# A change to a kernel

A Trainium2 kernel in raw Bass. Each change is traced through the code before it is run; then its result is given, and at the end why.

## The inputs

From the reference program:

~~~python
D_MODEL = 2048
BATCH = 1
SEQ = 256
DEPTH = 1
DEC_BATCH = 8
DEC_SEQ = 4
PAST_LEN = 1024
PAGE_SIZE = 128
HEAD_DIM = 64
MIX_A = D_MODEL // 2
H_A = MIX_A // HEAD_DIM
DIL_GROUPS = ((128, 1), (512, 4), (2048, 16))
WIN_MAX = 2048
N_BUCKETS = 32
MAX_DISTANCE = 2048
MIX_B = D_MODEL - MIX_A
H_B = 4
DV_B = MIX_B // H_B
DK_B = DV_B // 2
KEY_B = H_B * DK_B
GATE_RANK = 16
GATE_TAU = 16.0
GLA_CHUNK = 16
D_FF = ((8 * D_MODEL // 3 + 255) // 256) * 256
CONV_W = 3
EPS = 1e-6
ATTN_SCALE = HEAD_DIM ** -0.5
SPLIT_SIZES = (MIX_A, MIX_A, MIX_A, KEY_B, KEY_B, MIX_B, MIX_B, GATE_RANK)
IN_COLS = sum(SPLIT_SIZES)
kernel_name = 'hybrid_dilated_gla_convffn_step'
_drawn_inputs = setup_inputs
def setup_inputs(seed: int = 0) -> dict:
    key = jax.random.key(seed)
    ks = jax.random.split(key, 25)
    nrm = lambda i, shape, scale: scale * jax.random.normal(ks[i], shape, jnp.float32)
    gain = lambda i, shape: 1.0 + nrm(i, shape, 0.05)
    wbuf = min(WIN_MAX, PAST_LEN)
    return {
        'x_prompt': nrm(0, (BATCH, SEQ, D_MODEL), 1.0),
        'x_sample': nrm(1, (DEC_BATCH, DEC_SEQ, D_MODEL), 1.0),
        'cache_k_win': nrm(2, (DEPTH, DEC_BATCH, wbuf, H_A, HEAD_DIM), 1.0),
        'cache_v_win': nrm(3, (DEPTH, DEC_BATCH, wbuf, H_A, HEAD_DIM), 1.0),
        'state_gla': nrm(4, (DEPTH, DEC_BATCH, H_B, DK_B, DV_B), 1.0),
        'state_conv': nrm(5, (DEPTH, DEC_BATCH, CONV_W - 1, D_FF), 1.0),
        'c_prompt': nrm(6, (BATCH, D_MODEL), 1.0),
        'c_sample': nrm(7, (DEC_BATCH, D_MODEL), 1.0),
        'rel_bias': nrm(8, (N_BUCKETS, H_A), 0.5),
        'norm1_g': gain(9, (DEPTH, D_MODEL)),
        'norm2_g': gain(10, (DEPTH, D_MODEL)),
        'w_ada': nrm(11, (DEPTH, D_MODEL, 6 * D_MODEL), 0.5 * D_MODEL ** -0.5),
        'b_ada': nrm(12, (DEPTH, 6 * D_MODEL), 0.02),
        'w_in': nrm(13, (DEPTH, D_MODEL, IN_COLS), D_MODEL ** -0.5),
        'q_norm_g': gain(14, (DEPTH, HEAD_DIM)),
        'k_norm_g': gain(15, (DEPTH, HEAD_DIM)),
        'w_gate2': nrm(16, (DEPTH, GATE_RANK, KEY_B), GATE_RANK ** -0.5),
        'b_gate2': nrm(17, (DEPTH, KEY_B), 0.1),
        'a_out_g': gain(18, (DEPTH, HEAD_DIM)),
        'gla_out_g': gain(19, (DEPTH, DV_B)),
        'w_out': nrm(20, (DEPTH, D_MODEL, D_MODEL), D_MODEL ** -0.5),
        'w_up': nrm(21, (DEPTH, D_MODEL, 2 * D_FF), D_MODEL ** -0.5),
        'conv_w': nrm(22, (DEPTH, CONV_W, D_FF), CONV_W ** -0.5),
        'conv_b': nrm(23, (DEPTH, D_FF), 0.02),
        'w_down': nrm(24, (DEPTH, D_FF, D_MODEL), D_FF ** -0.5),
    }
def setup_inputs(seed=0):
    import zlib
    import numpy as np
    out = dict(_drawn_inputs(seed))
    spreads = {}
    factors = {'q_norm_g': 5.875, 'a_out_g': 5.344, 'gla_out_g': 8.0, 'conv_b': 27.297}
    for name, (base, spread) in spreads.items():
        noise = np.random.default_rng([zlib.crc32(name.encode()), seed]).standard_normal(out[name].shape)
        drawn = base * np.exp(spread * noise) if base else spread * noise
        out[name] = __import__('jax').numpy.asarray(drawn.astype(out[name].dtype))
    for name, factor in factors.items():
        out[name] = (out[name] * factor).astype(out[name].dtype)
    return out
~~~

## The kernel

This version passes the check below. Parts that the changes do not touch are left out, as marked.

~~~python
import math
from contextlib import ExitStack
import concourse.bass as bass
import numpy as np
from concourse import mybir
F32 = mybir.dt.float32
F32R = mybir.dt.float32r
ACT = mybir.ActivationFunctionType
ALU = mybir.AluOpType
AX_X = mybir.AxisListType.X
P = 128
D = 2048
SEQ = 256
NB, TS = 8, 4
NS = NB * TS
TOK = SEQ + NS
ROW = 320
# ... lines 18 to 36 left out
BUFS, CHUNK = 4, 1024
# ... lines 38 to 41 left out
CK = FAR + PAST // 2
KT = CK // P
# ... lines 44 to 58 left out
def constants():
    parts = []
# ... lines 61 to 94 left out
    rows = np.concatenate([prompt.reshape(-1, D), sample.reshape(-1, D)], 0)
    return np.ascontiguousarray(rows.reshape(-1, KD, P).transpose(2, 1, 0))
def vector_columns(v):
    rows = [v[n].reshape(-1, P) for n in ("norm1_g", "norm2_g", "b_ada")]
# ... lines 99 to 122 left out
    last = k[:, :, 4].transpose(0, 3, 6, 5, 1, 4, 2)
    return np.ascontiguousarray(np.concatenate([last.reshape(NB // 2, 2, P, 1024), near.reshape(NB // 2, 8, P, 1024)], 1))
def value_units(cache):
    v = cache[0][:, POSITIONS].reshape(NB // 2, 2, KT, P, 1024).transpose(0, 2, 1, 3, 4)
    return np.ascontiguousarray(v.reshape(NB // 2, 2 * KT, P, 1024))
# ... lines 128 to 135 left out
        self.sem, self.names, self.at = sem, names, 0
    def step(self, name):
        assert self.names[self.at] == name, (self.names[self.at], name)
        self.at = (self.at + 1) % len(self.names)
        return self.sem, 1
    def upto(self, name, turn=0):
        return self.sem, (turn + 1) * len(self.names) + self.names.index(name) + 1
def build(nc, a, o, bias_rows):
    ctx = ExitStack()
    with ctx:
        def sb(name, shape):
            return ctx.enter_context(nc.sbuf_tensor(name, shape, F32))
        def sem(name):
            return ctx.enter_context(nc.semaphore(name))
        def sbr(name, shape, within=ctx):
            return within.enter_context(nc.sbuf_tensor(name, shape, F32R))
        with ExitStack() as parts:
            parts.enter_context(nc.sbuf_tensor("before_v_parts", [P, 2560], F32))
            v_parts = sbr("v_parts", [P, DV], parts)[:, :]
        ring = sb("ring", [P, SLOTS, SLOT])
        xT = sb("xT", [P, KD, TOK])
        with ExitStack() as parts:
# ... lines 158 to 164 stand in the diff
        c32 = sb("c32", [P, KD, 32])
# ... lines 166 to 180 stand in the diff
            hlo = sbr("hlo", [P, KD, ROW], parts)[:, :, 0:TOK]
            whi = sbr("whi", [P, BUFS, CHUNK], parts)
            wlo = sbr("wlo", [P, BUFS, CHUNK], parts)
        rows_hi_lo = sb("rows_hi_lo", [P, 2 * KD * ROW])
        weights_hi_lo = sb("weights_hi_lo", [P, 2 * BUFS * CHUNK])
        ps = ctx.enter_context(nc.psum_tensor("ps", [P, 8, 512], F32))
        def cview(name, rows=P):
# ... lines 188 to 190 left out
        causal, causal_s, own_batch = cview("causal"), cview("causal_s", NS), cview("own_batch")
        sum_groups = cview("sum_groups")
        projf = proj[:, :, :].rearrange("p n c -> p (n c)")
        open_rows = [projf[:, c:c + 2048].rearrange("p (k c) -> p k c", k=4) for c in (4608, 6656)]
        cond = projf[:, 8704:8704 + KD * NC9].rearrange("p (k c) -> p k c", k=KD)
        c0, cn = CONST_LAYOUT["hot_p"][0], CONST_LAYOUT["mult_s"]
        temp = projf[:, 4608:4608 + cn[0] + cn[1] - c0]
# ... lines 198 to 200 left out
        relb = projf[:, 11300:11316]
        rel_rows = projf[:, 11328:11456]
        sq1 = [projf[:, t:t + 2 * TOK].rearrange("p (n c) -> p n c", n=2) for t in (8864, 9440, 10016, 10592, 11520, 12096)]
        sq1[4:4] = [work[:, t:t + 2 * TOK].rearrange("p (n c) -> p n c", n=2) for t in (0, 944)]
        sq2 = [work[:, t:t + 2 * TOK].rearrange("p (n c) -> p n c", n=2) for t in (0, 944)]
        lead_rows = [ring[:, :, 2048:2560], projf[:, 40 * TOK:40 * TOK + 2048].rearrange("p (k c) -> p k c", k=4)]
# ... lines 207 to 215 stand in the diff
        pr0 = 24 * TOK
        sqqk, prob = scratch(44 * TOK, 2, TOK), scratch(pr0, 2, 384)
        rsqk, probT = scratch(46 * TOK, 2, TOK), scratch(pr0 + 768, 2, 384)
        qkst = scratch(pr0 + 1536, 2, TOK)
        q_back = qkst[:, 0, :]
# ... lines 221 to 229 stand in the diff
            return s0[:, b // 2, b % 2, :]
        zb, ex, rso = work[:, 0:288], work[:, 288:576], work[:, 576:864]
        keep_g = work[:, 864:1152]
        qe, ke = work[:, 1152:1184], work[:, 1184:1216]
        attS = work[0:NS, 1216:1248]
        cumz = projf[:, 1152:1441]
        qp = projf[:, 1442:1698]
        ki = [projf[:, t:t + 256] for t in (1698, 1954, 6304, 6560)]
        att_rows = projf[:, 1698:2082]
        rb = projf[:, 2210:2219]
        dec = projf[:, 2220:2228]
        vbr = projf[:, 3456:4224].rearrange("p (t c) -> p t c", t=3)
        attT = projf[:, 4224:4608]
        kd = projf[:, 5760:6048]
        stp = projf[:, 6048:6304]
# ... lines 245 to 249 left out
        sqo = projf[:, 12544:13120].rearrange("p (j c) -> p j c", j=2)
        kdr = projf[:, 13120:13504].rearrange("p (t c) -> p t c", t=3)
        glrT = projf[:, 13504:13792]
        wg2 = qkS
        actT = projf[:, 0:KF * TOK].rearrange("p (n c) -> p n c", n=KF)
        tail = projf[:, KF * TOK:48 * TOK]
        gate_rows = projf[:, KD * TOK:KD * TOK + 4 * D].rearrange("p (l c) -> p l c", l=4)
        GW = 2 + SEQ + NB * 6
        gpad = work[:, 0:4 * GW].rearrange("p (n c) -> p n c", n=4)
# ... lines 259 to 267 stand in the diff
        gate_in = [sem(f"gate_slab_in{s}") for s in range(4)]
        lead_in = [sem(f"lead_slab_in{s}") for s in range(2)]
        first_in = [sem(f"first_slab_in{s}") for s in range(4)]
        fill_c, fill_warm = sem("condition_zeroed"), sem("warm_rows_filled")
        open_in = [sem(f"opening_slab_in{s}") for s in range(2)]
# ... lines 273 to 277 left out
        used = sem("chunks_used")
# ... lines 279 to 283 left out
        con_in, c_in, vec_in, rel_in, temp_in, gates_in, vrow_in = (
            sem(n) for n in ("con_in", "c_in", "vec_in", "rel_in", "temp_in", "gates_in", "vrow_in"))
# ... lines 286 to 288 left out
        k_out, v_out = sem("new_keys_out"), sem("v_rows_out")
# ... lines 290 to 295 left out
        PT_ = st("prep_tensor", "bias_p", "bias_s")
        PV_ = st("prep_vector", "zero_rel", "rel_rows", "bias_p", "bias_s0", "bias_s")
# ... lines 298 to 317 left out
        TT = st("pair_tensor", "v_rows", "scores", "probT", "out")
# ... lines 319 to 324 left out
        SO = st("sample_output_tensor", "probT", *(f"t{t}" for t in range(KT)), "v", "oT")
# ... lines 326 to 331 left out
        BV = st("late_ada_vector", "mod0", "mod1")
# ... lines 333 to 338 left out
        RG = st("gla_gated", "o")
# ... lines 340 to 350 left out
        FZ = st("first_fills", "keep", "zero_qd", "zero")
# ... lines 352 to 354 left out
        CH_IN, CH_OUT, CH_UP, CH_DOWN = 0, 96, 128, 304
# ... lines 356 to 426 left out
        LATE_AT = [24 + r // 2 * 4 for r in range(32)]
# ... lines 428 to 459 left out
        def late(name, G):
            return f"{name}{G % 2}", G // 2
        def head_pair(i, j):
            return 4 * (j // 2) + 2 * (i % 2) + j % 2
        def up_chunk(i, j):
# ... lines 465 to 475 stand in the diff
            return bass.AP(v.tensor, v.offset, [list(v.ap[0]), [apart, 2], [1, 512]])
        def unit_landed(x):
            return unit_in[x % HOMES], 16 * (x // HOMES + 1)
        def key_place(g, n):
            return 20 * g + (n + 2) % 10
# ... lines 481 to 484 left out
        block = ctx.enter_context(nc.Block())
        @block.sync
        def _(sp):
# ... lines 488 to 517 left out
            def out_half(w):
                n, c = out_chunk(2 * w)
                sp.wait_ge(lo_done, CH_OUT + 2 * w - 2)
                half_load(w_out, c // 2, n, out_slab(w)[0])
            def last_load(z):
                src = w_ada[:, z % KD, D * LATE_CHUNKS[2 + z // KD]:D * LATE_CHUNKS[2 + z // KD] + D]
                spare, at, _ = last_home(z)
                if z >= 4 and z not in (KD + 2, KD + 5):
                    sp.wait_ge(raw_used, RAW_OUT + z - (5 if z in (KD + 3, KD + 4) else 4) + 1)
                if spare:
                    sp.dma_start(gate_rows[:, at, :], src).then_inc(gate_in[at], 16)
                else:
                    sp.dma_start(ring[:, at, 0:D], src).then_inc(full[at], 16)
# ... lines 531 to 559 left out
            ada_load(10)
            sp.wait_ge(*NT[0].upto("s7"))
            ada_load(11)
            lead_load(4)
            lead_load(5)
            def unit_used(x):
# ... lines 566 to 585 stand in the diff
                src = a["cache_k_win"][g, k] if k < 10 else a["cache_v_win"][g, k - 10]
                sp.dma_start(unit_home(x), src.rearrange("p (h c) -> p h c", h=2)).then_inc(unit_in[x % HOMES], 16)
            def cache_loads(lo, hi):
                for x in range(lo, hi):
                    cache_load(x)
            asks = [(2 * w - 5.3, in_load, w) for w in range(4, 48)]
# ... lines 592 to 621 stand in the diff
            for _, ask, which in sorted(ends, key=lambda ask: ask[0]):
                ask(which)
            half = D_FF // 256
            columns = [0, half, 1, half + 1]
            for s in (0, 2):
                sp.wait_ge(lo_done, CH_UP - 2 + s)
# ... lines 628 to 631 left out
            for z in range(22, 26):
                last_load(z)
# ... lines 634 to 636 left out
            last_load(26)
            last_load(27)
# ... lines 639 to 642 left out
            last_load(28)
            last_load(29)
            half_loads(w_up, columns, CH_UP + 16, range(1, 3))
            last_load(30)
            last_load(31)
# ... lines 648 to 662 left out
        def _(pool):
# ... lines 664 to 673 left out
            pool.dma_start(gates[:, :], a["gates"]).then_inc(gates_in, 16)
# ... lines 675 to 689 left out
            with pool.Fori(0, PAIRS // 2) as i:
                for j in range(2):
# ... lines 692 to 700 left out
                    pool.dma_start(o["new_k"][bass.ds(p, 1)].rearrange("a p c -> p (a c)"), qkst[:, 1]).then_inc(k_out, 16)
                    pool.wait_ge(*TV.upto("vrows", p))
                    pool.sem_inc(pool_turns, 1)
                    cols = bass.ds(p * P, P)
                    vo = o["new_v_p"].rearrange("(t s) c -> s t c", s=P)
                    pool.dma_start(vo[:, :, cols], vrows).then_inc(v_out, 16)
                    pool.dma_start(o["new_v_s"][:, cols], vrows_s).then_inc(v_out, 16)
# ... lines 708 to 714 stand in the diff
            pool.wait_ge(*FV.upto("last", 10))
            pool.dma_start(o["new_conv"], last_taps).then_inc(conv_out, 16)
            for i in range(4):
                for h in range(2 if i < 3 else 1):
                    pool.wait_ge(*DV_.upto(f"u{h}", i))
# ... lines 720 to 722 left out
        def _(pe):
            mm, turn = nc.tensor.matmul, nc.tensor.transpose
            for s_ in (PT_, *NT, AT, BT, GT, TS_, TT, SB, SO, RT, OT):
                pe.sem_inc(s_.sem, len(s_.names))
            pe.sem_inc(used, BUFS)
            def biases():
                pe.wait_ge(temp_in, 32)
                pe.wait_ge(rel_in, 64)
                mm(ps[0:H_A, 6, :], relb[0:NBUCK, :], tview("hot_p", NBUCK), start=True,
                   stop=True).then_inc(*PT_.step("bias_p"))
                pe.wait_ge(*PV_.upto("rel_rows"))
                pe.wait_ge(*AF.upto("mod", 0))
                mm(ps[:, 5, :], rel_rows, tview("hot_s", P)[:, 0:512], start=True, stop=True)
                pe.wait_ge(*AA.upto("rows_a", 0))
                mm(ps[:, 3, 0:160], rel_rows, tview("hot_s", P)[:, 512:672], start=True,
                   stop=True).then_inc(*PT_.step("bias_s"))
            def idle_products(bank, n, rows=con):
                for _ in range(n):
                    mm(ps[:, bank, 0:256], rows[:, 0:P], rows[:, 0:256], start=True, stop=True)
            def norm_sum(norm, n):
                pe.wait_ge(*(NQ[norm].upto("a6") if n == 6 else NA[norm].upto("q7")))
                squares = sq2[n % 2] if norm else sq1[0 if n == 6 else 7]
                for k in range(2):
                    last = mm(ps[:, 4, 0:TOK], ones, squares[:, k, :], start=(n + k == 6), stop=(n + k == 8))
# ... lines 747 to 762 left out
            def early_slab(s):
                i, half = s // 8, s // 4 % 2
                if s == 8:
                    pe.wait_ge(*PV_.upto("bias_s"))
# ... lines 767 to 772 left out
            def early_turn(i, half):
                pe.wait_ge(*AA.upto("rows_b" if half else "rows_a", i))
                if half == 0:
                    pe.wait_ge(*AV.upto("mod", i - 1))
# ... lines 777 to 797 left out
            def late_ada(r):
                G = r // KD
# ... lines 800 to 802 left out
                if r % KD == 0:
                    pe.wait_ge(*BS.upto(*late("rows", G - 1)))
                    pe.wait_ge(*BV.upto(*late("mod", G - 1)))
# ... lines 806 to 811 left out
            def late_turn(G):
                pe.wait_ge(*BS.upto(*late("rows", G)))
                pe.wait_ge(*BV.upto(*late("mod", G - 1)))
# ... lines 815 to 819 left out
            def first_units():
                for j in range(8):
# ... lines 822 to 830 left out
                    last.then_inc(used, 1)
# ... lines 832 to 834 left out
            def unit(bank, u, chunks, between):
                for c in range(4):
# ... lines 837 to 843 left out
                    last.then_inc(used, 1)
                    between(c)
            def half_chunk(j):
# ... lines 847 to 861 left out
                last.then_inc(used, 1)
# ... lines 863 to 871 left out
            def in_chunk(j):
# ... lines 873 to 888 left out
                elif c == 0:
                    for t in range(2):
                        if n == 22 and t:
                            pe.wait_ge(*BV.upto(*late("mod", 1)))
# ... lines 893 to 902 left out
                last.then_inc(used, 1)
            def gate_rank():
                pe.wait_ge(gates_in, 16)
                pe.wait_ge(*AV.upto("mod", 3))
# ... lines 907 to 926 left out
            def head(h, r):
                if r == 0:
# ... lines 929 to 931 left out
                    mm(ps[:, 7, 0:TOK], wg2[:, P * h:P * h + P], glrT, start=True, stop=True).then_inc(*RT.step("z"))
# ... lines 933 to 944 left out
                if r == 4:
                    pe.wait_ge(*RV.upto("ki0", h))
                    mm(ps[0:NS, 7, 384:384 + NS], ke, qe_own, start=True, stop=True).then_inc(*RT.step("att_s"))
# ... lines 948 to 953 left out
                    turn(ps[0:NS, 4, SEQ:SEQ + P], kd[:, SEQ:TOK], ident).then_inc(*RT.step("kdrows"))
                if r == 5:
# ... lines 956 to 960 left out
                    mm(ps[:, 4, 0:DV], kdr[:, 1, :], vbr[:, 1, :], start=False, stop=True).then_inc(*RT.step("state"))
# ... lines 962 to 992 left out
            def pair(p, r):
# ... lines 994 to 999 left out
                if r == 2:
# ... lines 1001 to 1007 left out
                    last.then_inc(*TT.step("v_rows"))
# ... lines 1009 to 1014 left out
                    last.then_inc(*TT.step("scores"))
                if r == 4:
# ... lines 1017 to 1020 left out
                    last.then_inc(*TT.step("probT"))
                if r == 5:
# ... lines 1023 to 1030 left out
                    last.then_inc(*TT.step("out"))
            def out_product(m):
# ... lines 1033 to 1035 left out
                pe.wait_ge(lo_done, CH_OUT + m + 1)
                if m == 0:
                    pe.wait_ge(*OL.upto("l0"))
                    pe.wait_ge(tile_v, kept(22))
                    pe.wait_ge(*BV.upto(*late("mod", 1)))
# ... lines 1041 to 1056 left out
                last.then_inc(used, 1)
# ... lines 1058 to 1082 left out
            def query(g, i, j):
                return qd[g % 2][:, 32 * (4 * i + j):32 * (4 * i + j) + 32]
            def scores(g, n):
                if n == 8:
                    pe.wait_ge(*SQ.upto("qd", g))
# ... lines 1088 to 1092 left out
                if n < 8:
                    for i in range(4):
                        last = mm(ps[32 * i:32 * i + 32, 4, 256 * (n // 4):256 * (n // 4) + 256], query(g, i, n % 4),
                                  keys[:, i // 2, 256 * (i % 2):256 * (i % 2) + 256], start=(n % 4 == 0), stop=(n % 4 == 3))
                else:
                    for j in (2 * (n - 8), 2 * (n - 8) + 1):
                        for i in range(4):
                            last = mm(ps[32 * i:32 * i + 32, 5, 0:P], query(g, i, j), keys[:, j % 2, P * i:P * i + P],
                                      start=(j == 0), stop=(j == 3))
                last.then_inc(*SB.step(f"s{n}"))
            def new_scores(g):
                for j in range(4):
                    for i in range(4):
                        mm(ps[32 * i:32 * i + 32, 5, P:P + NS], query(g, i, j), kS[:, head_pair(i, j), :],
                           start=(j == 0), stop=(j == 3))
            def probabilities(g):
                pe.wait_ge(*SV.upto("norm", g))
                pe.wait_ge(*SU.upto("out", g - 1))
                for t in range(KT):
                    turn(ps[:, 6 + t // 4, P * (t % 4):P * (t % 4) + P], sc[:, P * t:P * t + P], ident)
# ... lines 1113 to 1119 stand in the diff
                    for i in range(4):
                        rows, at = slice(32 * i, 32 * i + 32), 256 * (i % 2)
                        v_rows = unit_home(value_place(g, t, i // 2))[:, :, at:at + 256]
                        last = mm(ps[rows, 7, :], sT[:, t, rows], v_rows, start=(t == 0), stop=False)
# ... lines 1124 to 1130 stand in the diff
                for j in range(4):
                    last = turn(ps[:, 6, P * j:P * j + P], orow[:, P * j:P * j + P], ident)
                last.then_inc(*SO.step("oT"))
            def head_sums(n):
                pe.wait_ge(*OA.upto(f"sq{n}"))
                if n:
                    pe.wait_ge(*OV.upto("ms0"))
                for k in range(4):
                    last = mm(ps[:, 4 + k, 0:TOK], halves, proj[:, 8 + 4 * n + k, :], start=True, stop=True)
# ... lines 1140 to 1203 left out
            for i in range(4):
                for kg in range(4):
                    for h in range(2):
# ... lines 1207 to 1210 left out
                        for kc in range(3):
# ... lines 1212 to 1225 left out
                            last.then_inc(used, 1)
        @block.scalar
        def _(act):
# ... lines 1229 to 1266 left out
            def hi(i, j, slabs, chunks, turn=16, n=CHUNK, loads=None):
# ... lines 1268 to 1270 left out
                act.wait_ge(used, i * turn + (chunks + j + 1))
                f(whi[:, j % BUFS, 0:n], ring[:, s % SLOTS, n * (at % 2):n * (at % 2) + n],
                  ACT.Copy).then_inc(hi_done, 1)
            def in_hi(j):
# ... lines 1275 to 1279 left out
                act.wait_ge(used, CH_IN + j + 1)
                if j < HALVED:
                    f(whi[:, j % BUFS, :], ring[:, slot, CHUNK * (j % 2):CHUNK * (j % 2) + CHUNK], ACT.Copy).then_inc(hi_done, 1)
# ... lines 1283 to 1286 left out
            def late_rows(G):
                act.wait_ge(raw_used, RAW_ADA2 + KD * G + KD)
                act.wait_ge(*BT.upto(*late("turn", G - 1)))
                if G == 0:
                    act.wait_ge(*AT.upto("turn_b", 3))
                f(mrow[:, :], ps[:, (3, 3, 5, 6)[G], :], ACT.Copy).then_inc(*BS.step(f"rows{G % 2}"))
            def spent(i, chunks, j):
                act.wait_ge(used, i * 16 + (chunks + BUFS + j))
            def ada_rows(i, half):
                act.wait_ge(raw_used, 8 * i + 4 * half + 4)
                act.wait_ge(*AT.upto("turn_a" if half else "turn_b", i - 1 + half))
                f(mrow[:, :], ps[:, 7 if half else 3, :], ACT.Copy).then_inc(*AA.step("rows_b" if half else "rows_a"))
# ... lines 1299 to 1304 left out
            def half_copy(j, r):
                act.wait_ge(tile_done, 3 * j + r + 1)
                if j >= 2:
                    act.wait_ge(*PV_.upto("bias_s"))
# ... lines 1309 to 1325 left out
            def early_copy(j):
                act.wait_ge(used, CH_IN + BUFS + j + 1)
                act.wait_ge(tile_a, j)
                f(proj[:, UNITS[CHUNKS[j][0]], :], ps[:, early_banks(j)[0], 0:TOK], ACT.Copy).then_inc(tile_a, 1)
            def tile_copy(n):
                act.wait_ge(used, CH_IN + BUFS + 4 * n + 4)
# ... lines 1332 to 1342 left out
            def last_silus():
                act.wait_ge(used, CH_IN + BUFS + CH_OUT)
# ... lines 1345 to 1353 left out
            def head(h, r):
# ... lines 1355 to 1361 left out
                if r == 3:
# ... lines 1363 to 1374 left out
                    f(vbr[0:NS, 2, :], ps[0:NS, 6, 0:256], ACT.Copy).then_inc(*RA.step("vrows"))
# ... lines 1376 to 1395 left out
            def pair(p, r):
# ... lines 1397 to 1409 left out
                if r == 5:
                    act.wait_ge(*TT.upto("probT", p))
                    act.wait_ge(*TT.upto("out", p - 1))
                    f(probT, ps[:, 6:8, 0:384], ACT.Copy).then_inc(*TA.step("probT"))
            def gated_hi(k):
                act.wait_ge(*RG.upto("o", k))
                if k == 0:
                    act.wait_ge(used, CH_IN + BUFS + CH_OUT - 1)
                f(hhi[:, 8 + 2 * k:10 + 2 * k, :], proj[:, 40 + 2 * k:42 + 2 * k, :], ACT.Copy).then_inc(*OG.step(f"h{k}"))
            def out_hi(m):
                slot, landed = out_slab(m // 2)
                act.wait_ge(full[slot], landed)
                act.wait_ge(used, CH_OUT + m + (3 if 2 <= m < 14 else 1))
# ... lines 1423 to 1425 left out
            for j in range(HALVED - 3, LAST):
# ... lines 1427 to 1444 left out
                if j - 1 in LATE_AT[KD - 1::KD]:
                    late_rows(LATE_AT.index(j - 1) // KD)
# ... lines 1447 to 1456 left out
                for p in range(PAIRS):
                    pair(p, j - pair_at(p))
                    if gates_now and j == pair_at(p) + 5 and j < CH_OUT:
# ... lines 1460 to 1465 left out
            def softmax(g):
                act.wait_ge(*SV.upto("max", g))
                f(sc, sc, ACT.Exp, bias=stat[:, 0:1], accum_out=stat[:, 1:2]).then_inc(*SA.step("exp"))
            def probabilities(g):
                act.wait_ge(*SO.upto("probT", g))
                act.wait_ge(*SO.upto("v", g - 1))
                f(sT[:, 0:4, :].rearrange("p t c -> p (t c)"), ps[:, 6, :], ACT.Copy)
                f(sT[:, 4, :], ps[:, 7, 0:P], ACT.Copy)
                f(sT[0:NS, 5, :], ps[0:NS, 7, P:2 * P], ACT.Copy).then_inc(*SA.step("probT"))
# ... lines 1475 to 1480 stand in the diff
            out_hi(1)
            for g in range(NB // 2):
                softmax(g)
                out_hi(3 * g + 2)
                probabilities(g)
# ... lines 1486 to 1530 left out
            def act_parts(c, wait):
                act.wait_ge(used, wait)
# ... lines 1533 to 1567 left out
            def down_hi(i, j):
# ... lines 1569 to 1573 left out
                act.wait_ge(used, i * 24 + (CH_DOWN + j + 1))
# ... lines 1575 to 1590 left out
        def _(dve):
# ... lines 1592 to 1594 left out
            v.memset(mrow[:, :], 1.0).then_inc(fill_warm, 1)
# ... lines 1596 to 1608 left out
            def biases():
                dve.wait_ge(*PT_.upto("bias_p"))
                v.tensor_tensor(btab, ps[0:H_A, 6, :], tview("mult_p", H_A), ALU.add).then_inc(*PV_.step("bias_p"))
                dve.wait_ge(*PT_.upto("bias_s"))
                ms = tview("mult_s", P)
                v.tensor_tensor(bias_s[:, 0:512], ps[:, 5, :], ms[:, 0:512], ALU.add)
                v.tensor_tensor(bias_s[:, 512:CK], ps[:, 3, 0:P], ms[:, 512:CK], ALU.add).then_inc(*PV_.step("bias_s0"))
                new = ps[:, 3, P:P + NS].rearrange("p (a c) -> p a c", a=1).to_broadcast([P, 4, NS])
                v.tensor_tensor(bias_s[:, CK:].rearrange("p (g c) -> p g c", g=4), new,
                                ms[:, CK:].rearrange("p (g c) -> p g c", g=4), ALU.add).then_inc(*PV_.step("bias_s"))
            def lo(i, j, chunks, turn=16, n=CHUNK):
# ... lines 1620 to 1622 left out
                v.tensor_tensor(wlo[:, j % BUFS, 0:n], ring[:, s % SLOTS, n * (at % 2):n * (at % 2) + n],
                                whi[:, j % BUFS, 0:n].bitcast(F32), ALU.subtract).then_inc(lo_done, 1)
            def out_lo(m):
                slot = out_slab(m // 2)[0]
                dve.wait_ge(hi_done, CH_OUT + m + 1)
# ... lines 1628 to 1634 left out
            def late_mod(G):
# ... lines 1636 to 1638 left out
                dve.wait_ge(*BT.upto(*late("turn", G)))
                v.tensor_tensor(modT[:, t:t + KD, :], src, bias.to_broadcast([P, KD, NC9]),
                                ALU.add).then_inc(*BV.step(f"mod{G % 2}"))
            def spent(i, chunks, j):
                dve.wait_ge(used, i * 16 + (chunks + BUFS + j))
            def mod(i):
# ... lines 1645 to 1648 left out
                last.then_inc(*AV.step("mod"))
# ... lines 1650 to 1704 left out
            def norm_group(j):
                dve.wait_ge(*AV.upto("mod", j))
# ... lines 1707 to 1735 left out
            def half_mod(z):
# ... lines 1737 to 1741 left out
                last.then_inc(*(AV if z else AF).step("mod"))
            def half_norm(z):
                k0 = 2 * z
                scaled, moved = (NF, NF) if z else (NS_[0], NG[0])
                dve.wait_ge(*(AV if z else AF).upto("mod", 0))
# ... lines 1747 to 1759 left out
            def in_lo(j):
                slot = in_slab(j // 2)[0]
                if j < HALVED:
                    dve.wait_ge(hi_done, CH_IN + j + 1)
                    v.tensor_tensor(wlo[:, j % BUFS, :], ring[:, slot, CHUNK * (j % 2):CHUNK * (j % 2) + CHUNK],
                                    whi[:, j % BUFS, :].bitcast(F32), ALU.subtract).then_inc(lo_done, 1)
# ... lines 1766 to 1782 left out
            def half_copy(j, r):
                if r < 3:
                    dve.wait_ge(tile_done, 3 * j + r + 1)
                else:
                    dve.wait_ge(used, CH_IN + BUFS + j + 1)
# ... lines 1788 to 1812 left out
            def early_copy(j):
                dve.wait_ge(used, CH_IN + BUFS + j + 1)
# ... lines 1815 to 1824 left out
            def tile_copy(n):
                dve.wait_ge(used, CH_IN + BUFS + 4 * n + 4)
# ... lines 1827 to 1830 left out
            def keep_ones():
# ... lines 1832 to 1836 left out
                v.memset(kept[:, :, 0:1], 0.0).then_inc(*FZ.step("keep"))
            def head(h, r):
# ... lines 1839 to 1851 left out
                if r == 2:
# ... lines 1853 to 1855 left out
                    dve.wait_ge(*FZ.upto("keep"))
# ... lines 1857 to 1900 left out
                if r == 6:
                    dve.wait_ge(*RT.upto("att_turned", h))
                    v.tensor_tensor(attT, ps[:, 7, 0:384], causal, ALU.mult).then_inc(*RV.step("att"))
                    v.tensor_tensor(attS, ps[0:NS, 7, 384:384 + NS], causal_s, ALU.mult).then_inc(*RV.step("att_s"))
# ... lines 1905 to 1931 left out
            def gate(n):
# ... lines 1933 to 1935 left out
                v.tensor_tensor(out, out, proj[:, 32 + 2 * h:34 + 2 * h, :], ALU.mult).then_inc(*RG.step("o"))
            pg = proj[:, :, :].rearrange("p (g n) c -> p g n c", n=8)
            def pair(p, r):
# ... lines 1939 to 1947 left out
                if r == 2:
                    dve.wait_ge(*TA.upto("rs", p))
                    if p:
                        dve.wait_ge(k_out, 16 * p)
# ... lines 1952 to 1960 left out
                if r == 3:
                    dve.wait_ge(*TT.upto("scores", p))
# ... lines 1963 to 1977 left out
                    dve.wait_ge(*TT.upto("v_rows", p))
                    if p:
                        dve.wait_ge(v_out, 32 * p)
                    v.tensor_copy(vrows, ps[:, 7, 0:256].rearrange("p (t c) -> p t c", t=2))
                    v.tensor_copy(vrows_s, ps[0:NS, 7, 256:384]).then_inc(*TV.step("vrows"))
                    dve.wait_ge(*TA.upto("exp", p))
                    v.reciprocal(stat[:, 8:12], stat[:, 4:8]).then_inc(*TV.step("recip"))
# ... lines 1985 to 1991 left out
                if r == 6:
                    dve.wait_ge(*TT.upto("out", p))
                    v.tensor_copy(proj[:, p, 0:SEQ], ps[:, 4, 0:SEQ]).then_inc(*TO.step("out"))
            def queries(g):
# ... lines 1996 to 2002 left out
                last.then_inc(*SQ.step("qd"))
            for j in range(HALVED - 3, LAST + 1):
# ... lines 2005 to 2014 left out
                if j - 2 in ADA_AT[7::8]:
                    i = 1 + ADA_AT[7::8].index(j - 2)
                    dve.wait_ge(*AT.upto("turn_b", i))
                    mod(i)
# ... lines 2019 to 2026 left out
                if HALVED < j < CH_OUT - 3:
# ... lines 2028 to 2032 left out
                if j - 2 in LATE_AT[KD - 1::KD]:
                    late_mod(LATE_AT.index(j - 2) // KD)
# ... lines 2035 to 2041 left out
                    if j != pair_at(p):
                        pair(p, j - pair_at(p))
                if j == LAST - 2:
                    out_lo(0)
                    gated_lo(0)
# ... lines 2047 to 2053 stand in the diff
                dve.wait_ge(*SB.upto("s7", g))
                dve.wait_ge(*SO.upto("probT", g - 1))
                sd = HD ** -0.5
                for out, src, bias in ((sc[:, 0:512], ps[:, 4, :], bias_s[:, 0:512]),
                                       (sc[:, 512:CK], ps[:, 5, 0:P], bias_s[:, 512:CK]),
                                       (sc[:, CK:CK + NS], ps[:, 5, P:P + NS], bias_s[:, g * NS + CK:g * NS + CK + NS])):
# ... lines 2060 to 2062 left out
                v.tensor_reduce(out=stat[:, 0:1], in_=sc, axis=AX_X, op=ALU.max,
                                negate=True).then_inc(*SV.step("max"))
            def norm_scores(g):
                dve.wait_ge(*SA.upto("exp", g))
                v.reciprocal(stat[:, 2:3], stat[:, 1:2]).then_inc(*SV.step("recip"))
                dve.wait_ge(*SV.upto("recip", g))
                v.tensor_scalar(sc, sc, stat[:, 2:3], None, ALU.mult).then_inc(*SV.step("norm"))
            def output(g):
                dve.wait_ge(*SO.upto("oT", g))
# ... lines 2072 to 2078 left out
            def gated(gate, tile, psum, out, steps, n, i):
                c = psum.shape[1]
                tmp = (out_tmp if steps is UV else tmp_s)[:, 64 * (n % 2):64 * (n % 2) + NS * c]
# ... lines 2082 to 2097 left out
            def out_tiles(e):
                dve.wait_ge(used, CH_OUT + BUFS + 2 * e + 2)
# ... lines 2100 to 2183 left out
            v.memset(gpad[:, :, 0:2], 0.0).then_inc(*FZ.step("zero"))
            dve.wait_ge(*FZ.upto("zero"))
# ... lines 2186 to 2245 left out
            def down_turn(i, end):
                def out(h):
                    dve.wait_ge(used, i * 24 + (CH_DOWN + BUFS + 21 + 3 * h))
# ... lines 2249 to 2253 left out
                def last_out():
# ... lines 2255 to 2258 left out
                    dve.wait_ge(used, 3 * 24 + (CH_DOWN + BUFS + 24))
                    dve.wait_ge(*DV_.upto("u1", 3))
                    gated(5 * KD, 15, ps[:, 3:4, :], lambda m: yst[:, 3, :], DE, 0, 0)
                for j in range(LEAD, end):
# ... lines 2263 to 2270 left out
                    v.tensor_tensor(wlo[:, jj % BUFS, 0:n], ring[:, (2 * kg + h) % SLOTS, CHUNK * kc:CHUNK * kc + n],
                                    whi[:, jj % BUFS, 0:n].bitcast(F32), ALU.subtract).then_inc(lo_done, 1)
# ... lines 2273 to 2293 left out
def kernel(**inputs):
# ... lines 2295 to 2297 left out
    tables, gates = constants(), gate_tables(inputs["w_in"], inputs["w_gate2"])
# ... lines 2299 to 2322 left out
~~~

## The check

Each version is built for the chip and then run in the instruction-level simulator with its race detector on. The run must end, and the outputs must be finite and agree with the reference within bounds. A version can fail by a data race, a semaphore race, a deadlock, NaN or inf, wrong values, a read of memory that it has not written, or a refusal by the build. The simulator fills memory that was never written with NaN and refuses most reads of bytes that still belong to an earlier tile.

## Change 1, to the kernel above

~~~diff
--- before.py
+++ after.py
@@ -158,7 +158,7 @@
             parts.enter_context(nc.sbuf_tensor("before_kdm", [P, 40 * TOK], F32))
             kdm = sbr("kdm", [P, NB * P], parts)[:, :]
         proj = sb("proj", [P, 48, TOK])
-        work = sb("work", [P, 2048])
+        work = sb("work", [P, 2048 + 256])
         keep = CONST_LAYOUT["sum_groups"][0] + NC9
         con = sb("con", [P, keep])
         small = sb("small", [P, 313])
@@ -166,15 +166,13 @@
         modT = sb("modT", [P, 6 * KD, NC9])
         with ExitStack() as parts:
             kd_parts = sbr("kd_parts", [P, P], parts)[:, :]
-        with ExitStack() as parts:
-            new_rows = parts.enter_context(nc.sbuf_tensor("new_rows", [P, 2048], F32))[:, :]
-            new_rows = new_rows.rearrange("p (h c) -> p h c", h=2)[0:NS, :, 0:512]
         gates = sb("gates", [P, 1024])
         kv_rows = gates[:, 0:512].rearrange("p (a c) -> p a c", a=4)
         qkS = gates[:, 512:1024]
         qS = qkS[:, 0:256].rearrange("p (n c) -> p n c", n=PAIRS)
         kS = qkS[:, 256:512].rearrange("p (n c) -> p n c", n=PAIRS)
-        mrow = sb("mrow", [P, 512])
+        wide_rows = sb("wide_rows", [P, 1024])
+        mrow = wide_rows[:, 0:512]
         sb("line_end", [P, 8])
         with ExitStack() as parts:
             hhi = sbr("hhi", [P, KD, ROW], parts)[:, :, 0:TOK]
@@ -207,9 +205,9 @@
         hraw = projf[:, 0:KD * TOK].rearrange("p (n c) -> p n c", n=KD)
         btab = work[0:H_A, 0:512]
         rs = work[:, 656:944]
-        bias_s = work[:, 1248:2016]
+        bias_s = work[:, 1280:2048]
         wglr = kv_rows[:, :, :].rearrange("p a (k c) -> p (a k) c", c=32)
-        stat = work[:, 2016:2032]
+        stat = work[:, 2048:2064]
         def scratch(lo, g, n):
             v = projf[:, lo:lo + g * n]
             return v.rearrange("p (g c) -> p g c", g=g)
@@ -221,9 +219,10 @@
         vrows, vrows_s = kv_rows[:, 2:4, :], work[0:NS, 1024:1152]
         bias_p = work[:, 0:1024].rearrange("p (j e c) -> p j e c", j=2, e=2)
         kv0 = 8 * TOK
-        qd = [projf[:, kv0 + 1024 + 512 * n:kv0 + 1536 + 512 * n] for n in range(2)]
-        sc = projf[:, kv0 + 2048:kv0 + 2720]
-        orow = projf[:, kv0 + 2720:kv0 + 3232]
+        qd = [projf[:, c:c + 512] for c in (3840, 6144)]
+        sc = projf[:, 10752:11424]
+        orow = work[:, 768:1280]
+        new_rows = [v.rearrange("p (h c) -> p h c", h=2) for v in (gates[0:NS, 0:512], projf[0:NS, 10176:10688])]
         sT = work[:, 0:768].rearrange("p (t c) -> p t c", t=6)
         s0 = ring[:, :, 2048:2560].rearrange("p s (e v) -> p s e v", e=2)
         def old_state(b):
@@ -259,9 +258,9 @@
         cv = work[:, 1224:1832].rearrange("p (n c) -> p n c", n=2)
         last_taps = gates[:, 0:KF * 18].rearrange("p (n c) -> p n c", n=KF)
         history = tail[:, 128:128 + KF * 16].rearrange("p (n b r) -> p n b r", n=KF, b=NB)
-        tmp_s, out_tmp = work[:, 1904:2032], work[:, 768:896]
+        tmp_s, out_tmp = work[:, 1904:2032], work[:, 2080:2208]
         yst = work[:, 0:1152].rearrange("p (n c) -> p n c", n=4)
-        HOMES = 22
+        HOMES = 23
         full = [sem(f"slot_full{s}") for s in range(SLOTS)]
         unit_in = [sem(f"cache_unit_in{h}") for h in range(HOMES)]
         raw_used = sem("raw_slabs_used")
@@ -465,11 +464,11 @@
             return j % 2 * 4 + j // 2 if i == 0 and j < 8 else j
         ringf = ring[:, :, :].rearrange("p s c -> p (s c)")
         UNIT_AT = [(ringf, c, 512) for c in (2048, 3072, 4096, 7680, 8704, 9728)]
-        UNIT_AT += [(ringf, 5120, 5632), (projf, 2304, 512), (projf, 5600, 512)]
+        UNIT_AT += [(ringf, 5120, 5632), (projf, 2304, 512), (projf, 4608, 512), (projf, 3328, 2304), (wide_rows, 0, 512)]
         UNIT_AT += [(rows_hi_lo, 0, 512), (rows_hi_lo, 5120, 512), (rows_hi_lo, 1024, 512), (rows_hi_lo, 6144, 512),
-                    (rows_hi_lo, 2048, 5120)]
+                    (rows_hi_lo, 2048, 5120), (projf, 9152, 512)]
         UNIT_AT += [(weights_hi_lo, c, 512) for c in (2048, 6144, 3072, 7168)]
-        UNIT_AT += [(projf, c, 512) for c in (6656, 7680, 9152, 10176)]
+        UNIT_AT += [(projf, c, 512) for c in (6656, 7680)]
         def unit_home(x):
             store, c, apart = UNIT_AT[x % HOMES]
             v = store[:, c:c + 512]
@@ -566,20 +565,21 @@
                 g, k = x // 20, x % 20
                 return SB.upto(f"s{(k - 2) % 10}", g) if k < 10 else SO.upto(f"t{(k - 10) // 2}", g)
             def cache_load(x):
-                if x < 8:
+                if x < 7:
                     sp.wait_ge(s0_out, 128)
                     sp.wait_ge(raw_used, RAW_OUT - 1 if x < 3 else RAW_OUT)
-                    if x == 7:
-                        sp.wait_ge(*TT.upto("v_rows", 3))
-                elif x == 8:
-                    sp.wait_ge(*TT.upto("v_rows", 6))
-                elif x < 18:
-                    sp.wait_ge(used, CH_OUT + BUFS - (3 if x < 11 else 2 if x < 14 else 1 if x < 16 else 0))
-                elif x < 20:
+                elif x < 10:
+                    sp.wait_ge(*TT.upto("v_rows", 5 if x == 9 else 3))
+                elif x == 10:
+                    sp.wait_ge(*BV.upto(*late("mod", 1)))
+                elif x < 16:
+                    sp.wait_ge(used, CH_OUT + BUFS - (3 if x < 13 else 2))
+                elif x == 16:
+                    sp.wait_ge(*RG.upto("o", 1))
+                elif x < 21:
+                    sp.wait_ge(used, CH_OUT + BUFS - (1 if x < 19 else 0))
+                elif x < HOMES:
                     sp.wait_ge(*TT.upto("out", PAIRS - 1))
-                elif x < 22:
-                    sp.wait_ge(k_out, 128)
-                    sp.wait_ge(*RG.upto("o", x - 18))
                 else:
                     sp.wait_ge(*unit_used(x - HOMES))
                 g, k = x // 20, x % 20
@@ -592,30 +592,31 @@
             asks += [(ADA_AT[a_ - 6] + 0.5, lead_load, a_) for a_ in (6, 7)]
             asks += [(ADA_AT[a_ - 4] + 1.2, lead_load, a_) for a_ in range(8, 24)]
             asks += [(LATE_AT[r - 2] + 1.4 if r >= 2 else ADA_AT[20 + r] + 1.2, late_load, r) for r in range(32)]
-            asks += [(LATE_AT[31] + 1.4, cache_load, x) for x in range(8)]
+            asks += [(LATE_AT[31] + 1.4, cache_load, x) for x in range(11)]
             for _, ask, which in sorted(asks, key=lambda ask: ask[0]):
                 ask(which)
-            cache_load(8)
             out_half(0)
             out_half(1)
-            cache_loads(9, 32)
+            cache_loads(11, 33)
             out_half(2)
             out_half(3)
-            cache_loads(32, 52)
+            cache_loads(33, 53)
             out_half(4)
             out_half(5)
-            cache_loads(52, 72)
+            cache_loads(53, 73)
             out_half(6)
-            cache_loads(72, 80)
+            cache_loads(73, 80)
             out_half(7)
             sp.wait_ge(*SB.upto("s7", 3))
-            last_load(0)
             last_load(2)
-            last_load(3)
             out_half(8)
             sp.wait_ge(*SO.upto("t0", 3))
+            last_load(0)
+            out_half(9)
+            sp.wait_ge(*SO.upto("t2", 3))
             last_load(1)
-            out_half(9)
+            sp.wait_ge(*SO.upto("v", 3))
+            last_load(3)
             ends = [(2 * w - 5.0, out_half, w) for w in range(10, 16)]
             ends += [(last_place(z - 4) + 1.2, last_load, z) for z in range(4, KD + 2)]
             ends += [(22.0, last_load, KD + 2), (23.0, last_load, KD + 5), (28.2, last_load, KD + 3), (28.3, last_load, KD + 4)]
@@ -708,7 +709,10 @@
             pool.wait_ge(v_out, 256)
             pool.wait_ge(*TT.upto("out", PAIRS - 1))
             pool.wait_ge(*BT.upto(*late("turn", 1)))
-            pool.dma_start(new_rows, o["new_v_s"].rearrange("t (h c) -> t h c", h=2)).then_inc(vrow_in, 16)
+            pool.wait_ge(*RG.upto("o", 2))
+            for i in range(2):
+                pool.dma_start(new_rows[i], o["new_v_s"].rearrange("t (h c) -> t h c", h=2)[:, :, 256 * i:256 * i + 256]
+                               ).then_inc(vrow_in, 16)
             pool.wait_ge(*OL.upto("l3"))
             pool.dma_start(history.rearrange("p n b r -> p (n b r)"), a["state_conv"].rearrange("p n c -> p (n c)")
                            ).then_inc(hist_in, 16)
@@ -1113,7 +1117,7 @@
                 turn(ps[0:NS, 7, P:2 * P], sc[:, CK:CK + NS], ident).then_inc(*SO.step("probT"))
             def values(g):
                 pe.wait_ge(*SA.upto("probT", g))
-                pe.wait_ge(vrow_in, 16)
+                pe.wait_ge(vrow_in, 32)
                 for t in range(KT):
                     for b in range(2):
                         pe.wait_ge(*unit_landed(value_place(g, t, b)))
@@ -1124,7 +1128,7 @@
                     last.then_inc(*SO.step(f"t{t}"))
                 for i in range(4):
                     rows, at = slice(32 * i, 32 * i + 32), 256 * (i % 2)
-                    last = mm(ps[rows, 7, :], sT[0:NS, KT, rows], new_rows[:, :, at:at + 256], start=False, stop=True)
+                    last = mm(ps[rows, 7, :], sT[0:NS, KT, rows], new_rows[i % 2], start=False, stop=True)
                 last.then_inc(*SO.step("v"))
             def output(g):
                 pe.wait_ge(*SA.upto("orow", g))
@@ -1475,6 +1479,8 @@
             def output(g):
                 act.wait_ge(*SO.upto("v", g))
                 act.wait_ge(*SO.upto("oT", g - 1))
+                if g == 0:
+                    act.wait_ge(v_out, 256)
                 f(orow, ps[:, 7, :], ACT.Copy).then_inc(*SA.step("orow"))
             gated_hi(2)
             gated_hi(3)
@@ -2047,7 +2053,8 @@
                     gated_lo(1)
                     dve.wait_ge(*PV_.upto("bias_s"))
                     dve.wait_ge(*TT.upto("v_rows", PAIRS - 1))
-                    v.memset(projf[:, kv0 + 1024:kv0 + 2048], 0.0).then_inc(*FZ.step("zero_qd"))
+                    v.memset(qd[0], 0.0)
+                    v.memset(qd[1], 0.0).then_inc(*FZ.step("zero_qd"))
                     dve.wait_ge(*FZ.upto("zero_qd"))
                     queries(0)
             def maxima(g):
~~~

### Trace

1. The diff in order.
   - `work` grows from 2048 to 2304 columns.
   - The `new_rows` overlay goes. `mrow` becomes the first half of `wide_rows` (1024 columns).
   - `bias_s` moves to work 1280:2048 and `stat` to 2048:2064.
   - `qd` moves to projf 3840 and 6144, `sc` to projf 10752:11424, and `orow` to work 768:1280. `new_rows` becomes two [32,2,256] pieces, in gates 0:512 and projf 10176:10688.
   - `out_tmp` moves to work 2080:2208, and `HOMES` becomes 23.
   - `UNIT_AT` gets a new list, `cache_load` new waits, and the SP order of cache and `last_load` changes.
   - The pool issues two DMAs on `vrow_in` behind `RG.upto("o", 2)`, and PE waits for 32.
   - ACT waits `v_out` 256 before the first `orow`.
   - DVE clears `qd` with two memsets.

2. Count of homes: ring 7 (0–6), projf 2304, 4608, 3328 and `wide_rows` (7–10), rows 5 (11–15), projf 9152 (16), weights 4 (17–20), projf 6656 and 7680 (21, 22). That is 23, as `HOMES` says. Home 9 covers 3328:3840 and 5632:6144. The projf homes do not meet `qd` (3840:4352, 6144:6656), `sc`, or `new_rows[1]` (10176:10688, directly after home 16).

3. Space grows by 256 + 512 columns, 3072 bytes per partition. The size of `con` is not printed, so no total can be formed. Both growths are multiples of 32 bytes, and the overlays `hhi` to `wlo` sit after `line_end` as before, so they still coincide with `rows_hi_lo` and `weights_hi_lo`.

4. Do first fills of projf homes overwrite live tiles? With TOK = 288, home 7 (2304:3328) covers tiles 8–11 and home 8 (4608:5632) tiles 16–19. These are k and v of pairs 0–3; both wait `TT.upto("v_rows", 3)`. Home 9 covers parts of tiles 11–13 and 19–21, up to pair 5, and waits v_rows 5. The v side closes on that turn. The k side depends on DVE's reading of tile 13 being ordered before PE's `v_rows`; the waits at the head of PE's r == 2 are left out. This remains a small doubt.

5. Can SP block for ever inside `asks`? `LATE_AT[31]` is 84, so loads 0–10 have key 85.4. `in_load` 45 has key 84.7 and precedes them; 46 and 47 (86.7, 88.7) follow. Chunks to j = 91 are therefore fed while SP waits. `late_mod(1)` stands where `j - 2` is 84, at j = 86, so x = 10 is released. x = 9 needs pair 5's r = 2 before the fed chunks run out; `pair_at` is left out, so this cannot be fixed exactly.

6. Does home 10 meet `mrow`? First fill: `BV.upto(*late("mod", 1))` follows DVE's wait on BT turn 1, so PE has read the rows of G = 1. Last use: units 10, 33, 56, 79, and 79 is g = 3, k = 19, read at t4. The next writer is `late_rows(2)`, which waits for the raw_used of 16 later products. Product 3 among them needs `last_load(3)`, issued after `SO.upto("v", 3)`. The chain closes.

7. Home 16 (9152:10176) overlies what `gate` reads for heads 0 and 1, tiles 32–35 (9216:10368). `gate` reads `proj[:, 32 + 2 * h:34 + 2 * h, :]`, and x = 16 waits RG o 1. `qkst` ends at 6912 + 1536 + 576 = 9024, so dropping `k_out` there is harmless. Home 22 ends at 8704, while the DMA source `qkst[:, 1]` starts at 8736. `q_back` ends at 8736 and is consumed before the awaited last `out`.

8. Homes 11–15 and 17–20 keep the waits −3, −3, −2, −2, −2 and −1, −1, 0, 0. For weights column 2048 (buffer 2), 95 chunks used includes chunk 94, and 94 % 4 = 2. That closes.

9. Do refills keep pace? x = 32 waits for unit 9 (s7 of g = 0); x = 52 for unit 29; x = 72 for 49. All lie before the next pair of `out_half`, and by x = 32 the values of g = 0 (10–19) and keys of g = 1 (20–29) are loaded. No cycle appears.

10. The last group's values are units 70–79, in homes 1–10. The early `last_load`s must avoid them. `last_home` is left out, but the waits fit this mapping: ring slot 1 (2816:4864) holds units 69–71, freed at t0; slot 3 (8448:10496) holds 72–74, freed at t2; gate row 1 (6656:8704) holds 67 and 68, keys, freed by s7; row 2 (8704:10752) holds `new_rows[1]`, freed by v 3. SP waits t0 for z = 0, t2 for z = 1, s7 for z = 2 and v 3 for z = 3. Rows 0 and 3 (home 8, `qd[1]`, `sc`) come later in SP order, after v 3, which PE reaches past its reads of `sc`.

11. `new_rows[0]` in gates 0:512 shares bytes with `vrows`. The pool waits `v_out` 256 and the last `out` before its DMA. `kS` is at 768 and up, untouched. `new_rows[1]` spans tiles 35–37: RG o 2 covers heads 1 and 2. Both DMAs add 16, and PE waits the full 32; the Trainium skill's DMA page says that only the full increments prove that all data landed, and here nothing weaker is used. The operand [32, 2, 256] matches the 512 output columns.

12. `orow` at work 768:1280 meets `vrows_s` (1024:1152), read by the pool's DMA; ACT's `v_out` 256 equals 8 × 2 × 16. The `rso` and `bias_p` bytes are dead, since ACT passed `gated_hi(3)` and PE is past v. `bias_s` starts at 1280, `sT` ends at 768. The running `out_tmp` no longer sits at 768, and 2080 + 64 + 64 = 2208 fits. The memset of `gpad` also hits 918:920 in `orow`; DVE's `output` waits `oT`, and the memset is printed later, though the calls between are left out.

13. `sc` is first written by DVE. Its tiles 37–39 are read by DVE's own `gate`; the order of gate(3) is not printed on DVE. ACT's `gated_hi(3)` before `softmax(0)` fits gates finished earlier.

14. The two `qd` memsets follow v_rows 7, covering k tiles 13–15 and v tiles 21–23. The increment sits on the second and DVE waits on it; completion is in queue order, so the first is done before `queries(0)` writes. `FZ.step` is called once, as the names demand.

15. Weighing: no printed line gives a fault. The riskiest access is unit 9's first fill over k tile 13, resting on v_rows 5 and unprinted waits; a race there or a block at x = 9 would be the way to fail. The riskiest one that closes is the mrow/unit overlap, closed by the `raw_used` wait of `late_rows(2)`. The forecast is a pass.

Verdict before the run: it passes the check (chance of passing: 73 in 100).

### Result

The version passed the check.

## Why change 1 passed

A near version read memory that it had not written, or went out of bounds:

~~~text
RuntimeError: Attempt to read data for sbuf tensor wide_rows (id: 21) accessed memory that's potentially conflicting with
  - new_rows (line 170, 
~~~

From that version to this one:

~~~diff
--- before.py
+++ after.py
@@ -167,7 +167,4 @@
         with ExitStack() as parts:
             kd_parts = sbr("kd_parts", [P, P], parts)[:, :]
-        with ExitStack() as parts:
-            new_rows = parts.enter_context(nc.sbuf_tensor("new_rows", [P, 2048], F32))[:, :]
-            new_rows = new_rows.rearrange("p (h c) -> p h c", h=2)[0:NS, :, 0:512]
         gates = sb("gates", [P, 1024])
         kv_rows = gates[:, 0:512].rearrange("p (a c) -> p a c", a=4)
@@ -226,4 +223,5 @@
         sc = projf[:, 10752:11424]
         orow = work[:, 768:1280]
+        new_rows = [v.rearrange("p (h c) -> p h c", h=2) for v in (gates[0:NS, 0:512], projf[0:NS, 10176:10688])]
         sT = work[:, 0:768].rearrange("p (t c) -> p t c", t=6)
         s0 = ring[:, :, 2048:2560].rearrange("p s (e v) -> p s e v", e=2)
@@ -612,5 +610,4 @@
             sp.wait_ge(*SB.upto("s7", 3))
             last_load(2)
-            last_load(3)
             out_half(8)
             sp.wait_ge(*SO.upto("t0", 3))
@@ -619,4 +616,6 @@
             sp.wait_ge(*SO.upto("t2", 3))
             last_load(1)
+            sp.wait_ge(*SO.upto("v", 3))
+            last_load(3)
             ends = [(2 * w - 5.0, out_half, w) for w in range(10, 16)]
             ends += [(last_place(z - 4) + 1.2, last_load, z) for z in range(4, KD + 2)]
@@ -711,5 +710,8 @@
             pool.wait_ge(*TT.upto("out", PAIRS - 1))
             pool.wait_ge(*BT.upto(*late("turn", 1)))
-            pool.dma_start(new_rows, o["new_v_s"].rearrange("t (h c) -> t h c", h=2)).then_inc(vrow_in, 16)
+            pool.wait_ge(*RG.upto("o", 2))
+            for i in range(2):
+                pool.dma_start(new_rows[i], o["new_v_s"].rearrange("t (h c) -> t h c", h=2)[:, :, 256 * i:256 * i + 256]
+                               ).then_inc(vrow_in, 16)
             pool.wait_ge(*OL.upto("l3"))
             pool.dma_start(history.rearrange("p n b r -> p (n b r)"), a["state_conv"].rearrange("p n c -> p (n c)")
@@ -1116,5 +1118,5 @@
             def values(g):
                 pe.wait_ge(*SA.upto("probT", g))
-                pe.wait_ge(vrow_in, 16)
+                pe.wait_ge(vrow_in, 32)
                 for t in range(KT):
                     for b in range(2):
@@ -1127,5 +1129,5 @@
                 for i in range(4):
                     rows, at = slice(32 * i, 32 * i + 32), 256 * (i % 2)
-                    last = mm(ps[rows, 7, :], sT[0:NS, KT, rows], new_rows[:, :, at:at + 256], start=False, stop=True)
+                    last = mm(ps[rows, 7, :], sT[0:NS, KT, rows], new_rows[i % 2], start=False, stop=True)
                 last.then_inc(*SO.step("v"))
             def output(g):
~~~

The place most easily broken is the home of the new rows beside home 10. In the near version `new_rows` was an overlay of 2048 columns opened just before `gates`, so it lay over `gates` (1024) and `wide_rows` (1024). Its view took columns 0:512 of each 1024-column half, in partitions 0 to 31: `gates` 0:512 and `wide_rows` 0:512.

Home 10, `(wide_rows, 0, 512)`, fills `wide_rows` 0:1024 with a cache unit. A read through `wide_rows` thus met bytes written as `new_rows`, the pair that the message names; the reading instruction is likely PE's product on unit 10.

The passing version drops the overlay. The line `new_rows = [v.rearrange(...) for v in (gates[0:NS, 0:512], projf[0:NS, 10176:10688])]` puts the second piece just behind home 16, which ends at 10176, and before `sc` at 10752.

The other lines fit that place. The pool waits `RG.upto("o", 2)`, since the piece touches tiles 35 to 37; PE waits for 32, since two DMAs add 16 each; `last_load(3)` waits `SO.upto("v", 3)`, likely because its row covers those columns. The rule comes from the message: in the simulator most reads may not touch bytes that another tensor wrote last. No chip run is shown.

The trace in hindsight. The forecast was right. Steps 2, 6 and 11 carried it: home 10 against `mrow`, and both pieces of `new_rows` against the homes and live tiles. No step worked out that the removed overlay reached `wide_rows`, so the risk that the near run shows was closed without being named.

Step 7 is false in "tiles 32–35": 9152:10176 starts in tile 31 (8928:9216) and takes its last 64 columns; those went unchecked.

Left-out lines or a guess: tile 13 in step 4, `pair_at` in step 5, the use of `q_back` in step 7, `last_home` in step 10, the call order in steps 12 and 13. In-order completion of the two memsets in step 14 was asserted without a page. For this simulator run the pass settles the doubts of steps 4 and 5: no race over tile 13 and no block at x = 9.

To carry over. When a buffer that lies under an overlay gets a new use, work out in columns which tensors the overlay's view covers, and check that neither writes bytes that the other still has to read.
